# A change to a kernel

A Trainium2 kernel in Tile. Each change is traced through the code before it is run; then its result is given, and at the end why.

## The inputs

From the reference program:

~~~python
D_MODEL = 1024
BATCH = 1
SEQ = 256
DEPTH = 2
PLE_DIM = 256
MIX_WIDTH = 256
N_BRANCH = 4
S5_WIDTH = MIX_WIDTH
S5_GROUP = 16
S5_GROUPS = S5_WIDTH // S5_GROUP
S5_STATE = 64
MLA_HEADS = 4
MLA_NOPE = 64
MLA_ROPE = 32
MLA_V = 64
MLA_Q_LORA = 192
MLA_KV_LORA = 128
Q_BLOCK = 128
HG_HEADS = 4
HG_K = 64
HG_V = 64
HG_CHUNK = 16
RET_HEADS = 4
RET_K = 64
RET_V = 64
RET_CHUNK = 64
D_FF = 3584
N_EXPERTS = 8
TOP_K = 2
D_FF_EXPERT = 3584
MOE_BLOCK = 128
N_DENSE = (DEPTH + 1) // 2
N_MOE = DEPTH // 2
ROPE_BASE = 10000.0
EPS = 1e-5
NEG_INF = -1e30
ALPHA = (2 * DEPTH) ** 0.25
BETA = (8 * DEPTH) ** -0.25
IN_SPLITS = (S5_WIDTH, MLA_Q_LORA, MLA_KV_LORA, MLA_ROPE,
             HG_HEADS * HG_K, HG_HEADS * HG_K, HG_HEADS * HG_V, HG_HEADS * HG_V,
             RET_HEADS * RET_K, RET_HEADS * RET_K, RET_HEADS * RET_V, RET_HEADS * RET_V,
             N_BRANCH * D_MODEL)
D_IN = sum(IN_SPLITS)
kernel_name = 'hybrid_gated_s5_mla_hgrn2_retnet_deepnorm'
~~~

The reference program's inputs, by name, type and shape:

~~~text
x: float32 [1, 256, 1024]
p: float32 [2, 1, 256, 256]
positions: int32 [1, 256]
w_in: float32 [2, 1024, 6752]
s5_a_re: float32 [2, 16, 64]
s5_a_im: float32 [2, 16, 64]
s5_log_dt: float32 [2, 16]
s5_b_re: float32 [2, 16, 64, 16]
s5_b_im: float32 [2, 16, 64, 16]
s5_c_re: float32 [2, 16, 16, 64]
s5_c_im: float32 [2, 16, 16, 64]
s5_d: float32 [2, 256]
s5_w_glu: float32 [2, 256, 256]
mla_q_norm: float32 [2, 192]
mla_kv_norm: float32 [2, 128]
mla_w_uq: float32 [2, 192, 384]
mla_w_ukv: float32 [2, 128, 512]
hg_lb_raw: float32 [2, 256]
hg_norm: float32 [2, 256]
ret_gn_g: float32 [2, 256]
ret_gn_b: float32 [2, 256]
w_branch: float32 [2, 4, 256, 1024]
w_o: float32 [2, 1024, 1024]
ln1_g: float32 [2, 1024]
ln1_b: float32 [2, 1024]
ff_w_gate: float32 [1, 1024, 3584]
ff_w_up: float32 [1, 1024, 3584]
ff_w_down: float32 [1, 3584, 1024]
moe_router: float32 [1, 1024, 8]
moe_w_gate: float32 [1, 8, 1024, 3584]
moe_w_up: float32 [1, 8, 1024, 3584]
moe_w_down: float32 [1, 8, 3584, 1024]
ple_w_gate: float32 [2, 1024, 1024]
ple_w_proj: float32 [2, 256, 1024]
ln2_g: float32 [2, 1024]
ln2_b: float32 [2, 1024]
~~~

## The kernel

This version passes the check below. Parts that the changes do not touch are left out, as marked.

~~~python
import math
from contextlib import ExitStack
import numpy as np
import concourse.bass as bass
import concourse.tile as tile
from concourse import mybir
from concourse._compat import with_exitstack
F32 = mybir.dt.float32
F32R = mybir.dt.float32r
I32 = mybir.dt.int32
U8 = mybir.dt.uint8
AF = mybir.ActivationFunctionType
OP = mybir.AluOpType
PSUM = bass.MemoryType.PSUM
AX = mybir.AxisListType
P = 128
T = 256
NT = 2
D = 1024
KD = D // P
DEPTH = 2
# ... lines 22 to 76 left out
def tile_trunk(ctx, tc, x, p, positions, w_in, s5_a_re, s5_a_im, s5_log_dt, s5_b_re, s5_b_im, s5_c_re, s5_c_im,
# ... lines 78 to 82 left out
    V, G_, S, PE = nc.vector, nc.gpsimd, nc.scalar, nc.tensor
# ... lines 84 to 86 left out
    wp = ctx.enter_context(tc.tile_pool(name="wp", bufs=1))
# ... lines 88 to 90 left out
    ph = {}
# ... lines 92 to 95 left out
    def mm_bank(name):
        return ps.tile([P, 512], F32, tag="mm", bufs=4, name=name)
    def ax_bank(name):
        return ps.tile([P, 512], F32, tag="ax", bufs=4, name=name)
    def tmp(name, shape=None):
        return ph["pool"].tile(shape or [P, 512], F32, tag="t2", bufs=ph["t2"], name=name)
    class Stream:
# ... lines 103 to 116 left out
                raw = slot[0].tile([P, src.shape[1], src.shape[2]], F32, tag=slot[1], bufs=slot[2], name="raw")
# ... lines 118 to 128 left out
        def ahead(self, upto):
            while self.split < min(upto, len(self.pieces)):
# ... lines 131 to 144 left out
            self.used += 1
            return r
# ... lines 147 to 152 stand in the diff
        return [(slice(r, r + per), ALL) for r in range(0, n, per)]
    side = []
    def start_side(gen):
        side.append([gen, 0])
        return side[-1]
# ... lines 158 to 167 left out
    def drain_side(s_, what=""):
        n = 0
        while s_ in side:
            step_side(s_)
            n += 1
        if n and dbg is not None:
            print("drained", what, n)
    def mm3(o, ah, al, bh, bl, start, stop):
        PE.matmul(o, ah, bh, start=start, stop=False)
        PE.matmul(o, ah, bl, start=False, stop=False)
        PE.matmul(o, al, bh, start=False, stop=stop)
# ... lines 179 to 239 left out
    def setup(ready, pad):
# ... lines 241 to 294 left out
        V.tensor_scalar(ctab, hh, 1.0, None, op0=OP.add)
# ... lines 296 to 306 left out
        V.tensor_tensor(near, zc, z, op=OP.is_equal)
        V.copy_predicated(em, near, ser)
        yield 1
        nre, nim, den, t1, t2 = (small(n) for n in ("nre", "nim", "den", "t1", "t2"))
        V.tensor_scalar(mag, em, 1.0, None, op0=OP.add)
# ... lines 312 to 338 left out
        cmul(V, pw(5), pw(4), pw(4), t1, t2)
        V.tensor_mul(mag, mag, mag)
        cmul(G_, (rtc[:, :, 1], rts[:, :, 1]), (u2c, u2s), (u2c, u2s), u1, u2)
        G_.memset(rtc[:, :, 0:1], 1.0)
        G_.memset(rts[:, :, 0:1], 0.0)
        yield 1
        cmul(V, pw(6), pw(5), pw(4), t1, t2)
        cmul(V, pw(7), pw(5), pw(5), t1, t2)
        for j, k in ((2, 4), (1, 5), (0, 6)):
            G_.tensor_copy(pwr[:, :, j], pwr[:, :, k])
            G_.tensor_copy(pwi[:, :, j], pwi[:, :, k])
        sq = [const.tile([P, 16, 1], F32, name=n) for n in ("sqc", "sqs")]
        rt1, rt2 = (pad[:, n:n + 512].rearrange("p (g m) -> p g m", g=16) for n in (0, 512))
        for j in range(1, 6):
            m = 1 << j
            h = m >> 1
            cmul(G_, sq, (rtc[:, :, h:h + 1], rts[:, :, h:h + 1]), (rtc[:, :, h:h + 1], rts[:, :, h:h + 1]),
                 rt1[:, :, 0:1], rt2[:, :, 0:1])
            bc = [q.to_broadcast([P, 16, m]) for q in sq]
# ... lines 358 to 364 stand in the diff
        bb = pad[:, 0:512].rearrange("p (n g c) -> p n g c", n=4, g=8)
# ... lines 366 to 369 left out
        bmt = pad[:, 512:1024].rearrange("p (n g h c) -> p n g h c", n=2, g=8, h=2)
        bm = [bmt[:, n] for n in range(2)]
        for o, (x0, x1), op in ((0, (b0, b1), OP.subtract), (1, (b1, b0), OP.add)):
# ... lines 373 to 379 left out
        c0t = pad[:, 1024:1280].rearrange("p (n h s) -> p n h s", n=2, h=2)
        c1t = pad[:, 1280:1792].rearrange("p (n h g s) -> p n h g s", n=2, h=2, g=2)
        for n, src in enumerate((s5_c_re, s5_c_im)):
            c0, c1 = c0t[:, n], c1t[:, n]
            nc.sync.dma_start(c0, dr(src, i * 16384, [[64, P], [8192, 2], [1, 64]]))
            for g in range(2):
# ... lines 386 to 393 stand in the diff
        for o, (a, ax), (b, bx), op in (
                (s5v[0], (px(pwr, 0), bmx[0]), (px(pwi, 0), bmx[1]), OP.subtract),
                (s5v[1], (px(pwr, 0), bmx[1]), (px(pwi, 0), bmx[0]), OP.add)):
            eng.tensor_tensor(o, a, ax, op=OP.mult)
            eng.tensor_tensor(w, b, bx, op=OP.mult)
# ... lines 399 to 411 stand in the diff
            S.copy(cx.rearrange("p g c -> p (g c)"), cp[:, 0:256])
# ... lines 413 to 435 stand in the diff
                (s5q[1], (px(pwr, 4), cmx[2]), (px(pwi, 4), cmx[0]), OP.subtract)):
            eng.tensor_tensor(o, a, ax, op=OP.mult)
            eng.tensor_tensor(w, b, bx, op=OP.mult)
            yield 2
# ... lines 440 to 448 stand in the diff
                          start=True, stop=True)
            S.copy(toep[:, :, 2 * b2:2 * b2 + 2, :], tb.rearrange("p (b g c) -> p g b c", b=2, g=8))
        s5.update(q=s5q, vt=vt, toep=toep, dec=dec, c=rtc[:, gs, :], s=rts[:, gs, :], d=d_col(i))
    def split_out(hi, lo, src, scale=None):
# ... lines 453 to 455 left out
        else:
            S.activation(hi, src, AF.Copy, scale=scale)
            V.scalar_tensor_tensor(lo, src, scale, hi.bitcast(F32), op0=OP.mult, op1=OP.subtract)
    def new_parts():
        return [act.tile([P, KD, T], F32R, tag=t, bufs=1, name=t) for t in ("xh", "xl")]
    def channel_parts(src, tt, hi, lo):
        tsl = slice(tt * P, tt * P + P)
        for h in range(2):
            tp = ax_bank("xtp")
            for k in range(4):
                PE.transpose(tp[:, k * P:(k + 1) * P], src[:, tt, (4 * h + k) * P:(4 * h + k + 1) * P], ident)
            split_out(hi[:, 4 * h:4 * h + 4, tsl], lo[:, 4 * h:4 * h + 4, tsl], tp.rearrange("p (k t) -> p k t", k=4))
    def rsqrt_eps(ap, scale, n):
        G_.tensor_scalar(ap, ap, scale, EPS, op0=OP.mult, op1=OP.add)
# ... lines 470 to 483 left out
    def gain_rows(g_d, b_d, i):
        gb = ph["pool"].tile([P, 2, D], F32, tag="gb", bufs=1, name="gb")
# ... lines 486 to 488 left out
    def proj_tok(hi, lo, key, n, name, pieces=4, by_tile=False):
# ... lines 490 to 510 left out
    def proj_feat(hi, lo, key, nf, name):
        banks = [mm_bank(name) for _ in range(nf // 2)]
        per = 8 // nf
        for q in range(KD // per):
            wh, wl = ws.take(*key, q // 2)
            for r in range(per):
                kk = per * q + r
                for f in range(nf):
                    o = banks[f // 2][:, (f % 2) * T:(f % 2 + 1) * T]
                    fs = slice(f * P, f * P + P)
                    mm3(o, wh[:, r, fs], wl[:, r, fs], hi[:, kk, :], lo[:, kk, :],
                        kk == 0 and f % 2 == 0, kk == KD - 1 and f % 2 == 1)
# ... lines 523 to 528 stand in the diff
    def s5_mixer(i, up, s5, res):
        while "q" not in s5:
            yield 1
        ud = tmp("ud").rearrange("p (g a) -> p g a", g=8)
        G_.tensor_tensor(ud, up, s5["d"][:, :, None].to_broadcast([P, 8, 64]), op=OP.mult)
        wps = [ax_bank("s5w0"), ax_bank("s5w1")]
        for g in range(8):
            for r in range(2):
                PE.matmul(wps[r][:, 64 * g:64 * g + 64], s5["vt"][r][:, g, :], up[:, g, :], start=True, stop=True)
        c2, s2 = (s5[k].rearrange("p g a -> p (g a)") for k in "cs")
# ... lines 539 to 545 left out
        G_.tensor_tensor(zc_, zc_, zd, op=OP.subtract)
        dec = s5["dec"].rearrange("p g a -> p (g a)")
        wr, wi = tmp("wr"), tmp("wi")
        V.tensor_tensor_scan(wr, dec, za, 0.0, op0=OP.mult, op1=OP.add)
        yield 1
        V.tensor_tensor_scan(wi, dec, zc_, 0.0, op0=OP.mult, op1=OP.add)
# ... lines 552 to 574 left out
        V.tensor_scalar(y2, y2, 0.044715, 1.0, op0=OP.mult, op1=OP.add)
# ... lines 576 to 578 left out
        V.scalar_tensor_tensor(ya, y2, 1.0, ya, op0=OP.add, op1=OP.mult)
        yt = f2(tmp("yt"))
        y4v = ya.rearrange("p (g a) -> p g a", g=8)
        for b in range(4):
            for q in range(4):
                dst = yt[32 * q:32 * q + 32].rearrange("p j (a b) -> p j a b", b=4)[:, :, :, b]
                src = y4v[32 * b:32 * b + 32, q::4, :]
                if (b + q) % 2:
                    S.activation(dst, src, AF.Copy, scale=0.5)
                else:
                    V.tensor_scalar(dst, src, 0.5, None, op0=OP.mult)
# ... lines 590 to 592 left out
        zps = ax_bank("s5z")
        for j in range(2):
            for k in range(2):
                PE.matmul(zps[:, 256 * j:256 * j + 256], glu[:, k, P * j:P * j + P], yt[:, k, :], start=k == 0, stop=k == 1)
        sg = tmp("sg")
# ... lines 598 to 603 stand in the diff
    def s5_input(ups):
        up = tmp("up", [P, 8, 64])
        for b in range(4):
            for q in range(4):
                dst = up[32 * b:32 * b + 32, q::4, :]
                src = ups[32 * q:32 * q + 32, :].rearrange("p (j a b) -> p j a b", j=2, b=4)[:, :, :, b]
                if (b + q) % 2:
                    S.copy(dst, src)
                else:
                    V.tensor_copy(dst, src)
        return up
    def tok_to_y(src, name, scale=None):
        tp = ax_bank(name)
        for f in range(2):
            for tt in range(NT):
                PE.transpose(tp[:, f * T + tt * P:f * T + tt * P + P], src[:, tt, f * P:f * P + P], ident)
        hi, lo = y_parts(name)
        split_out(hi.rearrange("p f t -> p (f t)"), lo.rearrange("p f t -> p (f t)"), tp, scale)
        return hi, lo
    def row_bcast(src, i, name):
        t = ph["pool"].tile([P, 256], F32, tag="rowb", bufs=3, name=name)
        nc.sync.dma_start(t, dr(src, i * 256, [[0, P], [1, 256]]))
        return t
    def silu2(ps_ap, name):
        t = sm.tile([P, 256], F32, tag="silu", bufs=2, name=name)
        S.activation(t, ps_ap, AF.Tanh, scale=0.5)
        o = ph["pool"].tile([P, 256], F32, tag="gate", bufs=4, name=name + "g")
# ... lines 631 to 643 stand in the diff
        S.activation(l1, e, AF.Ln, bias=1.0)
        for f in range(2):
# ... lines 646 to 661 stand in the diff
        for L in range(2):
            for c in range(n):
                for h in range(2):
                    hs = slice(64 * h, 64 * h + 64)
                    o = banks[h][:, (L * n + c) * P:(L * n + c + 1) * P]
# ... lines 667 to 674 stand in the diff
        idb = ident[:, None, :].to_broadcast([P, 4, P])
# ... lines 676 to 679 left out
        for j in range(8):
            m = 1 << j
            vw = lambda t: t.rearrange("p (n h m) -> p n h m", h=2, m=m)
            E, X = tmp("hgE"), tmp("hgX")
            S.activation(vw(E)[:, :, 1, :], vw(pm)[:, :, 1, :], AF.Exp)
            if j:
                S.activation(vw(E)[:, :, 0, :], vw(sm_)[:, :, 0, :], AF.Exp)
            V.tensor_mul(vw(X)[:, :, 1, :], vw(E)[:, :, 1, :], vw(q)[:, :, 1, :])
            if j:
                V.tensor_mul(vw(X)[:, :, 0, :], vw(E)[:, :, 0, :], vw(k)[:, :, 0, :])
            else:
                V.tensor_copy(vw(X)[:, :, 0, :], vw(k)[:, :, 0, :])
            if j < 7:
                V.tensor_tensor(vw(sm_)[:, :, 0, :], vw(sm_)[:, :, 0, :],
                                vw(pm)[:, :, 1, m - 1:m].to_broadcast([P, 256 // m, m]), op=OP.add)
                V.tensor_tensor(vw(pm)[:, :, 1, :], vw(pm)[:, :, 1, :],
# ... lines 696 to 709 left out
        while "v" not in late:
            yield 1
        v, gates = late["v"], late["g"]
# ... lines 713 to 717 left out
        for tt in range(NT):
            G_.tensor_tensor(gates[tt], gates[tt], ng, op=OP.mult)
# ... lines 720 to 725 left out
        V.tensor_tensor(o8, o8, ss[:, :, None].to_broadcast([P, 8, 64]), op=OP.mult)
# ... lines 727 to 732 stand in the diff
        for h in range(4):
# ... lines 734 to 740 left out
    def rope(dst, src, cos, sin, shape, half):
        n = shape[1] * shape[2] * shape[3]
        a, b = tmp("ropa"), tmp("ropb")
# ... lines 744 to 751 stand in the diff
            r = tmp("rrope")
# ... lines 753 to 755 left out
            rs.append(r)
# ... lines 757 to 763 stand in the diff
                PE.transpose(tp[:, c * P:(c + 1) * P], rs[tt][:, c * P:(c + 1) * P], ident)
            S.copy(rT[:, :, tt * P:(tt + 1) * P], tp.rearrange("p (c t) -> p c t", c=4))
        yield 1
        qT, kT = rT[:, 0:2, :], rT[:, 2:4, :]
        A = [tmp("rA%d" % h, [P, 4, P]) for h in range(2)]
        off = [ph["pool"].tile([P, 2, P], F32, tag="O%d" % h, bufs=1, name="rO%d" % h) for h in range(2)]
        bk = heads_scores(kT, qT, (T0, T1), (T0, T1), "rs")
# ... lines 771 to 775 left out
        bk = heads_scores(kT, qT, (T0,), (T1,), "ro")
        for h in range(2):
            V.tensor_tensor(off[h], bk[h][:, 0:256].rearrange("p (l t) -> p l t", l=2), dm(C_DOFF, h), op=OP.mult)
        gg, gb = row_bcast(ret_gn_g, i, "rgg"), row_bcast(ret_gn_b, i, "rgb")
        yield 1
        while "v" not in late:
            yield 1
        v, gates = late["v"], late["g"]
# ... lines 784 to 786 left out
        V.tensor_reduce(mu, o8, axis=AX.X, op=OP.add)
# ... lines 788 to 790 left out
        V.tensor_tensor(x8, o8, mu[:, :, None].to_broadcast([P, 8, 64]), op=OP.subtract)
        S.activation(sqv, xc, AF.Square)
        gbs = [ph["pool"].tile([P, 256], F32, tag="gateb", bufs=2, name="rgbt") for _ in range(NT)]
        for tt in range(NT):
            G_.tensor_tensor(gbs[tt], gates[tt], gb, op=OP.mult)
            G_.tensor_tensor(gates[tt], gates[tt], gg, op=OP.mult)
# ... lines 797 to 802 left out
        for tt in range(NT):
            xs = xc[:, tt * 256:tt * 256 + 256]
# ... lines 805 to 810 stand in the diff
        uq = t3("uq", [P, 2, 384])
# ... lines 812 to 820 left out
        G_.tensor_scalar(ms[:, :, 0], ms[:, :, 0], 1.0 / 192, None, op0=OP.mult)
        G_.tensor_scalar(ms[:, :, 1], ms[:, :, 1], 1.0 / 128, None, op0=OP.mult)
# ... lines 823 to 833 left out
        ta, tb = ax_bank("mta"), ax_bank("mtb")
# ... lines 835 to 841 left out
        V.tensor_scalar(cT[0:64, 1, :], tb[0:64, 0:T], qg_col(i)[1], None, op0=OP.mult)
# ... lines 843 to 845 left out
        for tt in range(NT):
            tsl = slice(tt * P, tt * P + P)
            qp = ax_bank("mqp")
# ... lines 849 to 857 left out
        for tt in range(NT):
            kp = ax_bank("mkp")
            PE.matmul(kp, cT[:, 2, tt * P:tt * P + P], ukv, start=True, stop=True)
            k4 = kp.rearrange("p (h d) -> p h d", h=4)
            S.copy(ks[:, tt, :, 0:64], k4[:, :, 0:64])
# ... lines 863 to 870 stand in the diff
                for h in range(4):
                    PE.transpose(tp[0:96, h * P:(h + 1) * P], src[:, tt, h, :], ident)
                S.copy(dst[0:96, :, tt * P:tt * P + P], tp[0:96, :].rearrange("p (h t) -> p h t", h=4))
# ... lines 874 to 879 left out
        for tt, hs in units:
            n = (tt + 1) * P
            sp = ax_bank("msc")
            for c, h in enumerate(hs):
                PE.matmul(sp[:, c * n:(c + 1) * n], qT[0:96, h, tt * P:tt * P + P], kT[0:96, h, 0:n], start=True, stop=True)
            sc = tmp("msc")
            scv = sc.rearrange("p (c n) -> p c n", n=n)
            mk = cst[:, C_ATT + T - n:C_ATT + T]
# ... lines 888 to 895 left out
        for (tt, hs), sc in zip(units, scs):
            wt = tmp("mwt")
            tp = ax_bank("mwp")
            for c in range(4):
                PE.transpose(tp[:, c * P:(c + 1) * P], sc[:, c * P:(c + 1) * P], ident)
            S.copy(wt, tp)
            yield 1
            o = ax_bank("mo")
# ... lines 904 to 910 left out
        V.reciprocal(rv, rv)
# ... lines 912 to 917 stand in the diff
        last = None
        for e in units:
# ... lines 920 to 933 left out
    def plan(i):
# ... lines 935 to 970 left out
        else:
            for c in range(2):
                ple(c)
            plan_ffn(ws.add, range(NE), moe_w_gate, moe_w_up, moe_w_down,
# ... lines 975 to 987 stand in the diff
            g = []
            for tt in range(NT):
                S.copy(v[:, tt, :], b[tt][:, 0:256])
# ... lines 991 to 1003 stand in the diff
        pump()
        c = proj_tok(xh, xl, ("c", i), 352, "pc")
        cs = ph["pool"].tile([P, NT, 352], F32, tag="cs", bufs=1, name="cs")
        for tt in range(NT):
            S.copy(cs[:, tt, :], c[tt][:, 0:352])
        gens[1] = start_side(mla_mixer(i, cs, res))
        pump()
        qk = proj_tok(xh, xl, ("qk", i), 512, "pqk")
        gens[3] = start_side(ret_mixer(i, ret_rope(qk), rl, res))
        pump()
        val_gate(("vg", i), rl)
        flat = lambda t, b: t[:, 2 * b:2 * b + 2, :].rearrange("p f t -> p (f t)")
        thg = {}
        def gates(n):
            other = len(thg) % 2
            thg[n] = (act if other else ph["pool"]).tile([P, KD, T], F32, tag="pr" if other else "thg", bufs=1, name="thg")
            for h in range(2):
                g = proj_feat(xh, xl, (("g", n, h), i), 4, "pgt")
# ... lines 1022 to 1026 left out
        def branch(n, first=False, last=False):
            drain_side(gens[n], "mixer %d of layer %d" % (n, i))
            y = res[n]
            dump("y%s%d" % ("abcd"[n], i), y[0].bitcast(F32))
            if first:
                drain_side(first_, "S5 matrices")
                acc.append(act.tile([P, KD, T], F32, tag="x", bufs=1, name="acc"))
            if last:
                parts.extend(new_parts())
            for h in range(2):
                wh, wl = ws.take("br", n, i)
                for b in range(2):
                    o = mm_bank("pbr")
                    for f in range(2):
                        fs = slice((2 * b + f) * P, (2 * b + f + 1) * P)
                        for kk in range(2):
                            mm3(o[:, f * T:(f + 1) * T], wh[:, kk, fs], wl[:, kk, fs], y[0][:, kk, :], y[1][:, kk, :],
# ... lines 1044 to 1047 left out
                    else:
                        V.scalar_tensor_tensor(tv, tv, 1.0, o, op0=OP.add, op1=OP.mult)
                        (V if last else G_).tensor_tensor(av, av, tv, op=OP.add)
# ... lines 1051 to 1056 stand in the diff
        branch(o[0], True)
        gates(o[2])
# ... lines 1059 to 1071 left out
    def ln_parts(src, add, gb, todo, banks, fill=None):
# ... lines 1073 to 1087 left out
    def out_proj(i, mh, ml):
        xt = load_x(i)
        gb = gain_rows(ln1_g, ln1_b, i)
        pt = tmp("pt", [P, NT, 256])
        nc.sync.dma_start(pt, dr(p, i * T * 256, [[256, P], [256 * P, NT], [1, 256]]))
        pj = ph["pool"].tile([P, NT, D], F32, tag="pj", bufs=1, name="pj")
        banks = [[mm_bank("pta") for _ in range(2)] for _ in range(NT)]
        todo, late = [], 2
# ... lines 1096 to 1122 left out
        xh, xl = ln_parts(xt, add, gb, todo, banks, fill)
        pr = act.tile([P, NT, D], F32, tag="pr", bufs=1, name="pr")
        G_.tensor_scalar(pr, xt, ALPHA, None, op0=OP.mult)
# ... lines 1126 to 1141 left out
    def ffn(units, nt, before, down_end, after=None):
# ... lines 1143 to 1163 left out
        def hidden():
            return [ph["pool"].tile([P, 4, nt * P], F32R, tag="ht" + t, bufs=2, name="ht" + t) for t in "hl"]
        def up_tok(u, j):
            bk = {}
            hi, lo = u["x"]
            for w in ("fg", "fu"):
                bk[w] = mm_bank("pff")
# ... lines 1171 to 1180 left out
            def turn():
                yield 1
                tp = mm_bank("ftp")
                for c in range(4):
                    PE.transpose(tp[:, c * P:(c + 1) * P], g[:, c * P:(c + 1) * P], ident)
# ... lines 1186 to 1191 stand in the diff
                u["acc"] = [[ax_bank("pdn") for _ in range(2)] for _ in range(nt)]
            todo, late = [], 2 if last and nt > 1 else 0
            for c in range(4):
                kk = 4 * j + c
                w = u["take"]("fd", j, c // 2, further=c <= 4 - late)
                lh, ll = (t[:, c, :] for t in h2)
                if c >= 4 - late:
                    todo.append(((lh, ll), w, kk == 0, kk == 27))
                    continue
                for tt in range(nt):
                    tsl = slice(tt * P, tt * P + P)
# ... lines 1203 to 1209 stand in the diff
        for n, u in enumerate(units):
            for j in range(7):
# ... lines 1212 to 1215 left out
                if after:
# ... lines 1217 to 1223 stand in the diff
        def add(tt, h, b):
# ... lines 1225 to 1231 stand in the diff
        l = i // 2
        wr = ph["pool"].tile([P, KD, NE], F32, tag="wr", bufs=1, name="wr")
        nc.sync.dma_start(wr, dr(moe_router, l * D * NE, [[NE, P], [NE * P, KD], [1, NE]]))
        wrh, wrl = (ph["pool"].tile([P, KD, NE], F32R, tag="wr" + t, bufs=1, name="wr" + t) for t in "hl")
# ... lines 1236 to 1239 left out
        def route():
# ... lines 1241 to 1243 left out
            lp, lq = ax_bank("lp"), ax_bank("lq")
            for kk in range(KD):
                mm3(lp[0:8, 0:T], wrh[:, kk, :], wrl[:, kk, :], xh[:, kk, :], xl[:, kk, :], kk == 0, kk == KD - 1)
            lgt = tmp("lgt")
            S.copy(lgt[0:8, 0:T], lp[0:8, 0:T])
# ... lines 1249 to 1280 left out
        def prepare(pcol, scol, wcol, e):
# ... lines 1282 to 1296 left out
            tp = ax_bank("ohp")
# ... lines 1298 to 1324 left out
        drain_side(r_, "route")
# ... lines 1326 to 1332 left out
        def before(e, j):
            if j == 0:
                drain_side(state["p"], "preparation of %d" % e)
# ... lines 1336 to 1341 left out
        drain_side(es[-1]["side"], "last")
        many = nc.values_load(cnt[0:1, 0:1], min_val=0, max_val=T)
        with tc.If(many > P):
# ... lines 1345 to 1348 left out
            with tc.For_i(0, NE, 1) as ei:
# ... lines 1350 to 1361 left out
                drain_side(start_side(prepare(lambda tt: now[:, 0, tt:tt + 1], lambda tt: now[:, 1, tt:tt + 1],
                                              lambda tt: now[:, 2, tt:tt + 1], e_)))
                ffn([e_], 1, lambda n, j: None, down_end)
                drain_side(e_["side"])
    for i in range(DEPTH):
# ... lines 1367 to 1369 left out
    ws.start(1, 2)
# ... lines 1371 to 1396 stand in the diff
            moe(i, xt, xh, xl, pj, pr)
            for tt in range(NT):
                normalize(pr, tt, row_stats(pr, tt), gb)
                nc.sync.dma_start(out[0, tt * P:(tt + 1) * P, :], pr[:, tt, :])
        dump("x2_%d" % i, pr)
        pool.__exit__(None, None, None)
    _ms.__exit__(None, None, None)
# ... lines 1404 to 1408 left out
def kernel(**inputs):
# ... lines 1410 to 1412 left out
    from concourse import mybir as _mybir
    from concourse.bass_utils import run_bass_kernel_spmd as _run
# ... lines 1415 to 1429 left out
~~~

## The check

Each version is built for the chip and then run in the instruction-level simulator with its race detector on. The run must end, and the outputs must be finite and agree with the reference within bounds. A version can fail by a data race, a semaphore race, a deadlock, NaN or inf, wrong values, a read of memory that it has not written, or a refusal by the build. The simulator fills memory that was never written with NaN and refuses most reads of bytes that still belong to an earlier tile. Tile gives a tile its slot at its first write; tiles of one tag take their slots in the order in which the code first writes them, while other ready work may be reordered; a deadlock over slots is found when the kernel is built. The race detector takes semaphore waits and drains, with what follows from them, as order. Queue order serves between TensorE's matmuls and transposes, except in the row-tile case below; on another engine it does not order a compute instruction's write after an earlier compute instruction's read, whatever the distance. It also counts as data races, when nothing orders them, two engines on one PSUM bank and 32-partition quadrant, reads included; two matmuls from different row tiles of one tiling mode into one bank and quadrant; and two Pool instructions in which different Q7 cores both read or both write the same 16 partitions, the cores being counted from each operand's start partition. A wait on an engine's compute instruction covers its earlier compute instructions. Most reads of SBUF or PSUM bytes last written under another tensor's name are refused, padding included.

## Change 1, to the kernel above

~~~diff
--- before.py
+++ after.py
@@ -147,6 +147,7 @@
         def next(self):
             self.ahead(self.used + HL_BUFS)
     RAW_BUFS, HL_BUFS, MORE_BUFS = 3, 3, 4
+    T2 = 14
     ws = Stream()
     ALL = slice(None)
     def halves(n, per):
@@ -358,7 +359,7 @@
             cmul(G_, (rtc[:, :, m:2 * m], rts[:, :, m:2 * m]), (rtc[:, :, 0:m], rts[:, :, 0:m]), bc,
                  rt1[:, :, 0:m], rt2[:, :, 0:m])
             yield 2 if j < 5 else 3
-    def s5_setup(i, s5, pad):
+    def s5_setup(i, s5, pad, bank, turn):
         eng = G_
         gs = slice(8 * i, 8 * i + 8)
         small8 = [P, 8, 16]
@@ -386,8 +387,8 @@
                 eng.tensor_scalar(c1[:, :, g, :], c0, m16[:, g:g + 1], None, op0=OP.mult)
             c1s.append(c1)
         yield 2
-        s5v = [ph["pool"].tile([P, 8, 4, 32], F32, tag="t4", bufs=3, name=n) for n in ("s5vr", "s5vi")]
-        w = ph["pool"].tile([P, 8, 4, 32], F32, tag="t4", bufs=3, name="s5w")
+        s5v = [ph["pool"].tile([P, 8, 4, 32], F32, tag="t4", bufs=ph["t4"], name=n) for n in ("s5vr", "s5vi")]
+        w = ph["pool"].tile([P, 8, 4, 32], F32, tag="t4", bufs=ph["t4"], name="s5w")
         px = lambda a, j: a[:, gs, j:j + 4][:, :, :, None].to_broadcast([P, 8, 4, 32])
         mx = lambda a: a[:, :, None, :].to_broadcast([P, 8, 4, 32])
         bmx = [mx(b.rearrange("p g h c -> p g (h c)")) for b in bm]
@@ -399,13 +400,14 @@
             yield 2
             eng.tensor_tensor(o, o, w, op=op)
             yield 1
-        dec = tmp("dec", [P, 8, 64])
+        dec = s5p.tile([P, 8, 64], F32, tag="dec", bufs=1, name="dec")
         eng.tensor_copy(dec, mag[:, gs][:, :, None].to_broadcast([P, 8, 64]))
         eng.memset(dec[:, :, 0:1], 0.0)
         yield 2
+        yield from turn()
         cm = []
         for n, c1 in enumerate(c1s):
-            cp = ax_bank("cp")
+            cp = bank("cp")
             for h in range(2):
                 PE.transpose(cp[:, h * P:(h + 1) * P], c1[:, h].rearrange("p g s -> p (g s)"), ident)
             cx = pad[:, 256 * n:256 * n + 256].rearrange("p (g c) -> p g c", g=8)
@@ -413,23 +415,25 @@
             cm.append(cx)
         cn = pad[:, 1024:1280].rearrange("p (g c) -> p g c", g=8)
         eng.tensor_scalar(cn, cm[1], -1.0, None, op0=OP.mult)
-        vt = [ph["pool"].tile([P, 8, P], F32, tag=n, bufs=1, name=n) for n in ("s5tr", "s5ti")]
+        vt = [s5p.tile([P, 8, P], F32, tag=n, bufs=1, name=n) for n in ("s5tr", "s5ti")]
         yield 1
         for r in range(2):
+            yield from turn()
             for h in range(2):
-                tp = ax_bank("vtp")
+                tp = bank("vtp")
                 for g in range(4):
                     PE.transpose(tp[:, g * P:(g + 1) * P], s5v[r][:, 4 * h + g].rearrange("p r c -> p (r c)"), ident)
                 S.copy(vt[r][:, 4 * h:4 * h + 4, :].rearrange("p g s -> p (g s)"), tp)
             yield 1
-        kp = ax_bank("kp")
+        yield from turn()
+        kp = bank("kp")
         for g in range(8):
             o = kp[:, 32 * g:32 * g + 32]
             PE.matmul(o, s5v[0][:, g].rearrange("p r c -> p (r c)"), cm[0][:, g], start=True, stop=False)
             PE.matmul(o, s5v[1][:, g].rearrange("p r c -> p (r c)"), cn[:, g], start=False, stop=True)
         kr = pad[:, 1792:2048]
         S.copy(kr, kp[:, 0:256])
-        s5q = [ph["pool"].tile([P, 8, 4, 32], F32, tag=n, bufs=1, name=n) for n in ("s5qr", "s5qi")]
+        s5q = [s5p.tile([P, 8, 4, 32], F32, tag=n, bufs=1, name=n) for n in ("s5qr", "s5qi")]
         cmx = [mx(c) for c in (cm[0], cm[1], cn)]
         for o, (a, ax), (b, bx), op in (
                 (s5q[0], (px(pwr, 4), cmx[0]), (px(pwi, 4), cmx[1]), OP.subtract),
@@ -440,9 +444,10 @@
             eng.tensor_tensor(o, o, w, op=op)
             yield 1
         yield 1
-        toep = ph["pool"].tile([P, 8, 4, 32], F32, tag="s5to", bufs=1, name="toep")
+        toep = s5p.tile([P, 8, 4, 32], F32, tag="s5to", bufs=1, name="toep")
+        yield from turn()
         for b2 in range(2):
-            tb = ax_bank("tb")
+            tb = bank("tb")
             for b in range(2):
                 bb = 2 * b2 + b
                 PE.matmul(tb[:, 256 * b:256 * b + 256], cst[:, C_E + 32 * (3 - bb):C_E + 32 * (3 - bb) + P], kr,
@@ -523,6 +528,9 @@
             if q < KD // per - 1:
                 pump()
         return banks
+    def y_turn(n):
+        while ORDER.index(n) >= ph["branches"] + 2:
+            yield 1
     def y_parts(name):
         return [ph["pool"].tile([P, 2, T], F32R, tag="y" + q, bufs=2, name=name + q) for q in "hl"]
     f2 = lambda t: t.rearrange("p (f t) -> p f t", f=2)
@@ -598,6 +606,7 @@
         S.activation(sg, zps, AF.Tanh, scale=0.5)
         yield 1
         V.scalar_tensor_tensor(sg, sg, 1.0, yt.rearrange("p f t -> p (f t)"), op0=OP.add, op1=OP.mult)
+        yield from y_turn(0)
         hi, lo = y_parts("ya")
         split_out(hi.rearrange("p f t -> p (f t)"), lo.rearrange("p f t -> p (f t)"), sg, 0.5)
         res[0] = (hi, lo)
@@ -631,13 +640,14 @@
         V.scalar_tensor_tensor(o, t, 1.0, ps_ap, op0=OP.add, op1=OP.mult)
         return o
     def hgrn_in(i, qps, fps):
+        own = act.tile([P, 4, 512], F32, tag="pr", bufs=1, name="hg")
+        q, k, pm = (own[:, n] for n in range(3))
         xm, e = tmp("xm"), tmp("hge")
         th_ = tmp("hgt")
         V.tensor_scalar(xm, fps, -1.0, 40.0, op0=OP.mult, op1=OP.min)
         S.activation(th_, qps, AF.Tanh, scale=0.5)
         over = tmp("over")
         V.scalar_tensor_tensor(over, fps, -1.0, xm, op0=OP.mult, op1=OP.subtract)
-        q = tmp("hgq")
         V.scalar_tensor_tensor(q, th_, 1.0, qps, op0=OP.add, op1=OP.mult)
         S.activation(e, xm, AF.Exp)
         l1, l2 = tmp("l1"), tmp("l2")
@@ -646,16 +656,14 @@
             fs = slice(f * T, f * T + T)
             S.activation(l2[:, fs], e[:, fs], AF.Ln, bias=1.0, scale=lb[:, 2 * i + f:2 * i + f + 1])
         V.tensor_sub(xm, xm, l1)
-        k = tmp("hgk")
         S.activation(k, xm, AF.Exp)
-        pm = tmp("hgp")
         V.tensor_sub(pm, l2, l1)
         for f in range(2):
             fs = slice(f * T, f * T + T)
             V.tensor_scalar(k[:, fs], k[:, fs], lbk[:, 2 * i + f:2 * i + f + 1], None, op0=OP.mult)
             V.scalar_tensor_tensor(pm[:, fs], over[:, fs], lbz[:, 2 * i + f:2 * i + f + 1], pm[:, fs],
                                    op0=OP.mult, op1=OP.add)
-        return q, k, pm
+        return q, k, pm, own[:, 3]
     def heads_scores(lhs, rhs, lhs_sl, rhs_sl, name):
         banks = [ax_bank(name + "0"), ax_bank(name + "1")]
         n = len(lhs_sl)
@@ -667,8 +675,7 @@
                     PE.matmul(o, lhs[hs, L, lhs_sl[c]], rhs[hs, L, rhs_sl[c]], start=True, stop=True)
         return banks
     T0, T1 = slice(0, P), slice(P, 2 * P)
-    def hgrn_mixer(i, q, k, pm, late, res):
-        sm_ = tmp("hgs")
+    def hgrn_mixer(i, q, k, pm, sm_, late, res):
         G_.memset(sm_, 0.0)
         A = [tmp("hgA%d" % h, [P, 4, P]) for h in range(2)]
         off = None
@@ -727,6 +734,7 @@
         for tt in range(NT):
             V.tensor_mul(ob[:, tt * 256:tt * 256 + 256], ob[:, tt * 256:tt * 256 + 256], gates[tt])
         yield 1
+        yield from y_turn(2)
         res[2] = tok_to_y(ob.rearrange("p (a c) -> p a c", a=2), "yc", 0.5)
     def heads_out(A, off, v, name):
         o = ax_bank(name)
@@ -744,8 +752,8 @@
         vw = lambda t: t[:, 0:n].rearrange("p (h c d) -> p h c d", c=2, d=half)
         V.tensor_tensor(vw(a), src, cos, op=OP.mult)
         V.tensor_tensor(vw(b), src, sin, op=OP.mult)
-        G_.tensor_tensor(dst[:, :, 0, :], vw(a)[:, :, 0, :], vw(b)[:, :, 1, :], op=OP.subtract)
-        G_.tensor_tensor(dst[:, :, 1, :], vw(a)[:, :, 1, :], vw(b)[:, :, 0, :], op=OP.add)
+        V.tensor_tensor(dst[:, :, 0, :], vw(a)[:, :, 0, :], vw(b)[:, :, 1, :], op=OP.subtract)
+        V.tensor_tensor(dst[:, :, 1, :], vw(a)[:, :, 1, :], vw(b)[:, :, 0, :], op=OP.add)
     def ret_rope(qkps):
         rs = []
         for tt in range(NT):
@@ -757,7 +765,7 @@
         return rs
     def ret_mixer(i, rs, late, res):
         yield 2
-        rT = ph["pool"].tile([P, 4, T], F32, tag="t4", bufs=3, name="rT")
+        rT = ph["pool"].tile([P, 4, T], F32, tag="t4", bufs=ph["t4"], name="rT")
         for tt in range(NT):
             tp = ax_bank("rtp")
             for c in range(4):
@@ -805,6 +813,7 @@
             V.tensor_mul(xs, xs, gates[tt])
             V.tensor_add(xs, xs, gbs[tt])
         yield 1
+        yield from y_turn(3)
         res[3] = tok_to_y(xc.rearrange("p (a c) -> p a c", a=2), "yd", 0.5)
     def mla_mixer(i, cn, res):
         t3 = lambda name, shape: ph["pool"].tile(shape, F32, tag="t3", bufs=3, name=name)
@@ -863,8 +872,8 @@
             G_.tensor_copy(ks[:, tt, :, 64:96], kpe[:, tt, None, :].to_broadcast([P, 4, 32]))
             S.copy(vs[:, tt, :].rearrange("p (h d) -> p h d", h=4), k4[:, :, 64:128])
         yield 1
-        qT = ph["pool"].tile([P, 4, T], F32, tag="t4", bufs=3, name="mqT")
-        kT = ph["pool"].tile([P, 4, T], F32, tag="t4", bufs=3, name="mkT")
+        qT = ph["pool"].tile([P, 4, T], F32, tag="t4", bufs=ph["t4"], name="mqT")
+        kT = ph["pool"].tile([P, 4, T], F32, tag="t4", bufs=ph["t4"], name="mkT")
         for src, dst in ((qs, qT), (ks, kT)):
             for tt in range(NT):
                 tp = ax_bank("mtp")
@@ -912,6 +921,7 @@
         o8 = ob.rearrange("p (a d) -> p a d", a=8)
         V.tensor_tensor(o8, o8, rv[:, :, None].to_broadcast([P, 8, 64]), op=OP.mult)
         yield 1
+        yield from y_turn(1)
         res[1] = tok_to_y(ob.rearrange("p (a c) -> p a c", a=2), "yb")
     ORDER = (2, 1, 3, 0)
     def plan_ffn(add, units, wg, wu, wd, r_in, r_out, extra=None):
@@ -975,13 +985,12 @@
                      lambda w, e, r, k, c, n: rows(w, (l * NE + e) * D + r * P, k, c, n, FF),
                      lambda w, e, r, k, c, n: rows(w, (l * NE + e) * FF + r * P, k, c, n, D),
                      lambda e, j: ple(LATE_GATE[e, j]) if (e, j) in LATE_GATE else None)
-    def mixers(i, xh, xl, ready):
-        s5, res, hl, rl = {}, {}, {}, {}
+    def mixers(i, xh, xl, s5, ready):
+        res, hl, rl = {}, {}, {}
         def prepare_s5():
             pad = act.tile([P, 2048], F32, tag="x", bufs=1, name="pad")
-            if i == 0:
-                yield from setup(ready, pad)
-            yield from s5_setup(i, s5, pad)
+            yield from setup(ready, pad)
+            yield from s5_setup(0, s5, pad, ax_bank, lambda: ())
         def val_gate(key, late, by_tile=False):
             b = proj_tok(xh, xl, key, 512, "pvg", by_tile=by_tile)
             v = tmp("hv", [P, NT, 256])
@@ -991,13 +1000,12 @@
                 g.append(silu2(b[tt][:, 256:512], "sg%d" % tt))
             late.update(v=v, g=g)
             pump()
-        first_ = start_side(prepare_s5())
+        first_ = start_side(prepare_s5()) if i == 0 else None
         val_gate(("ig", i), hl, True)
         qf = proj_feat(xh, xl, ("qf", i), 4, "pqf")
         while "lb" not in ready:
             step_side(first_)
-        q, k, pm = hgrn_in(i, qf[0], qf[1])
-        gens = {2: start_side(hgrn_mixer(i, q, k, pm, hl, res))}
+        gens = {2: start_side(hgrn_mixer(i, *hgrn_in(i, qf[0], qf[1]), hl, res))}
         pump()
         u = proj_feat(xh, xl, ("u", i), 2, "pu")
         gens[0] = start_side(s5_mixer(i, s5_input(u[0]), s5, res))
@@ -1051,6 +1059,7 @@
                     if last:
                         split_out(flat(parts[0], 2 * h + b), flat(parts[1], 2 * h + b), av, 0.5)
                 pump()
+            ph["branches"] += 1
         o = ORDER
         gates(o[0])
         gates(o[1])
@@ -1186,6 +1195,7 @@
                 split_out(*h2, tp.rearrange("p (c t) -> p c t", c=4))
             return h2, start_side(turn())
         def down(u, j, h2, side_, last):
+            ph["spare"] = False
             if side_:
                 drain_side(side_, "turn")
             if j == 0:
@@ -1203,7 +1213,9 @@
                     for h in range(2):
                         hs = slice(512 * h, 512 * h + 512)
                         mm3(u["acc"][tt][h], lh[:, tsl], ll[:, tsl], w[0][:, 0, hs], w[1][:, 0, hs], kk == 0, kk == 27)
+                ph["spare"] = c in (0, 1)
                 pump()
+            ph["spare"] = False
             if j == 6:
                 down_end(u, todo)
         pending = None
@@ -1217,7 +1229,7 @@
                     after(n, j)
                 pending = now
         down(*pending, True)
-    def dense(i, xh, xl, pj, pr, gb):
+    def dense(i, xh, xl, pj, pr, gb, s5):
         for c in range(4):
             ple_quarter(i, c, xh, xl, pj, pr)
         res = []
@@ -1225,7 +1237,12 @@
             hs = slice(512 * h, 512 * h + 512)
             V.tensor_add(pr[:, tt, hs], pr[:, tt, hs], b)
         def end(u, todo):
+            drain_side(s5_, "S5 matrices")
             res.extend(ln_parts(pr, add, gb, todo, u["acc"]))
+        def turn():
+            while not ph["spare"]:
+                yield 1
+        s5_ = start_side(s5_setup(i + 1, s5, ph["pool"].tile([P, 2048], F32, tag="pad", bufs=1, name="pad"), mm_bank, turn))
         ffn([dict(x=(xh, xl), take=lambda w, *k, **kw: ws.take(w, 0, *k, **kw))], NT, lambda n, j: None, end)
         return res
     def moe(i, xt, xh, xl, pj, pr):
@@ -1371,26 +1388,30 @@
     ws.start(1)
     small_loads(nc.sync)
     ws.start()
-    ready = set()
+    ready, s5 = set(), {}
+    s5_pool = tc.tile_pool(name="s5", bufs=1)
+    s5p = s5_pool.__enter__()
     xh, xl = new_parts()
     for tt in range(NT):
         channel_parts(x0, tt, xh, xl)
-    _ms = tc.manual_schedule(engines={mybir.EngineType.Pool, mybir.EngineType.PE})
+    _ms = tc.manual_schedule(engines={mybir.EngineType.Pool, mybir.EngineType.DVE})
     _ms.__enter__()
     for i in range(DEPTH):
         pool = tc.tile_pool(name="mix%d" % i, bufs=1)
-        ph.update(pool=pool.__enter__(), t2=15)
-        mh, ml = mixers(i, xh, xl, ready)
+        ph.update(pool=pool.__enter__(), t2=T2, t4=3, branches=0)
+        mh, ml = mixers(i, xh, xl, s5, ready)
         assert not side
         pool.__exit__(None, None, None)
+        if i == DEPTH - 1:
+            s5_pool.__exit__(None, None, None)
         pool = tc.tile_pool(name="ffn%d" % i, bufs=1)
-        ph.update(pool=pool.__enter__(), t2=4)
+        ph.update(pool=pool.__enter__(), t2=4, t4=3, spare=False)
         if i == DEPTH - 1:
             ws.grow(ph["pool"], MORE_BUFS)
         xt, xh, xl, pj, pr, gb = out_proj(i, mh, ml)
         dump("x1_%d" % i, xt)
         if i % 2 == 0:
-            xh, xl = dense(i, xh, xl, pj, pr, gb)
+            xh, xl = dense(i, xh, xl, pj, pr, gb, s5)
             for tt in range(NT):
                 nc.sync.dma_start(x_mid[tt * P:(tt + 1) * P, :], pr[:, tt, :])
         else:
~~~

### Trace

1. The hunks in order.
- `T2 = 14`: tag "t2" in the mixer pool goes from 15 to 14 slots.
- `s5_setup` takes `bank` and `turn`; "t4" bufs come from `ph["t4"]`; `dec`, `vt`, `s5q`, `toep` move to a new pool `s5p`; four `yield from turn()` points precede the PSUM groups.
- `y_turn(n)`: each mixer's `y_parts` ("yh"/"yl", 2 slots) waits on `ph["branches"]`.
- `hgrn_in`: `q`, `k`, `pm`, `sm_` become quarters of one `act` tile, tag "pr", 1 slot.
- `rope`: two GpSimd ops move to VectorE.
- "t4" bufs renamed in `ret_mixer` and `mla_mixer`, value 3.
- `mixers`: `s5` is passed in; `first_` is None for layer 1.
- `down`: sets `ph["spare"]`.
- `dense`: starts `s5_setup(i + 1, ...)` on "mm" banks with a new 8 KiB `pad` in the ffn pool.
- Main: pool "s5" opened and closed; the manual schedule covers Pool and DVE instead of Pool and PE.

2. Does `first_ = None` break the trace in layer 1? `while "lb" not in ready` is skipped, since `ready` was filled in layer 0. `drain_side(first_, ...)` tests `while s_ in side`; `side` holds lists, so None is absent and the loop does not run.

3. Does the shared `s5` dict hand layer 1 stale tiles? `s5.update(...)` is the last statement of `s5_setup`, and `end` calls `drain_side(s5_, ...)` at `j == 6`, before layer 1 is traced. The dict then holds the layer-1 tiles, with `gs = slice(8, 16)`. The layer-0 tiles of `s5p` are last read in `s5_mixer(0)`, so the single slots are free. `mag`, `pwr`, `rtc` were already read by layer 1 from a different mixer pool than layer 0's, so they outlive the phase.

4. Can `turn` spin for ever in that drain? `down` sets `ph["spare"] = False` after its loop and then calls `down_end`; a generator still before a `turn()` would yield endlessly. Pumps with `spare` true: c = 0, 1 in each of 7 `down` calls, 14 in all; in the last, `late = 2` skips only c = 2, 3. The turns needed: `cp`, two for `vtp`, `kp`, `tb`, five. The yields before the first printed turn add to 2+3+3+2 = 10 plus those of lines 366 to 379; between `kp` and `tb` there are 7 units. How `pump` weighs yields (lines 158 to 167) is left out. Every block also pumps in the up projections, and all but the last at c = 2, 3, so the units advance outside the windows, and the generator starts before block 0. The count leaves ample room.

5. Do the "mm" allocations of the side deadlock? "mm" has 4 slots. In `ffn` the four "ax" banks are the accumulators, `u["acc"]` being 2×2 for `nt = 2`, which explains the switch. At `down(j)` the up-projection banks of block j+1 are already written, and their readers need no later "mm" tile in the printed lines; the `up` variant for `nt = 2` (lines 1143 to 1163) is left out. Each side group allocates at most 2 tiles (`cp` n = 0, 1; `tp` h = 0, 1; `tb` b2 = 0, 1), and each is evacuated by `S.copy` before the next yield. Here a new "mm" tile of the side waits only on earlier-written tiles whose readers were traced before it.

6. PSUM flags in `kp`: each g opens with `start=True` and closes with the next matmul, g = 0 on columns 0:32 through g = 7 on 224:256. With PE no longer in the manual schedule, could g+1's start fall between g's pair? The Trainium skill, "PSUM — Partial Sum Buffer", states that a second `first_mm` clears the bits of the whole bank, which would turn the add into an overwrite. All 16 matmuls write one tile in one bank, and Tile's bank-level tracking keeps same-bank TensorE writes in queue order; the same holds for `proj_feat`, whose `f % 2 == 1` group relies on following the `f % 2 == 0` start.

7. Tag "pr", one slot of 8 KiB. `own` is 4×512×4 = 8192 bytes, equal to `thg` (8×256×4) and `pr` (2×1024×4). Order of first writes in layer 0: `own`, then `thg[1]` from `gates(o[1])` (`other = 1`), later the fourth gate tile, then `pr`. `gates(o[1])` is traced before `branch(o[0], True)` drains the HGRN mixer. If `own` were still read in instructions traced after `thg[1]`'s first write and depending on it, a cycle would form. `own` is read only in the `for j in range(8)` loop, as far as printed; that side starts after the second projection and is pumped through `u`, `c`, `qk`, `vg` and `gates(o[0])`. The writer of `thg` is left out (lines 1022 to 1026). Under DVE program order a VectorE writer traced before the loop's end would hang; with five projection phases of pumps between, the eight trips finish first on any sensible pump rate.

8. Layer 1's `own` takes the slot of `pr` from `dense`, last read by `ln_parts` and `dma_start(x_mid..., pr...)`. Neither depends on layer-1 work, so the slot frees. All four quarters are written under the name "hg" before reading: `q` by `scalar_tensor_tensor`, `k` by `Exp`, `pm` by `tensor_sub`, `sm_` by `G_.memset`.

9. `y_turn` with `ORDER = (2, 1, 3, 0)`: mixers 2 and 1 (indices 0, 1) pass at `branches = 0`; mixer 3 (index 2) passes at 1; mixer 0 (index 3) at 2. `branch(o[k])` drains its mixer with `branches = k`, and k ≥ k+2 is false, so the drain ends. At most two y pairs are live, matching `bufs=2`.

10. "t2" pressure: five long-lived tiles (`q`, `k`, `pm`, `sm_`, `dec`) leave the tag and one slot is removed, a net relief of four. A stalled mixer 0 holds `sg`, and mixer 3 holds `xc`, until `branch` runs; `branch` allocates no printed "t2" tile.

11. Space. `s5p` holds 2 + 2×4 + 2×4 + 4 = 22 KiB. The mixer pool loses 20 KiB of tags and 2 KiB of "t2", so that phase is unchanged. The ffn0 phase gains 22 + 8 (`pad`) + 12 ("t4") = 42 KiB. The mixer phase carried 13×2 = 26 KiB more in "t2" before (15 against 4 is 11 slots, 22 KiB, corrected), plus 20 KiB S5, 12 KiB "t4", 8 KiB "thg" and more, against ffn0's `pj` 8, `gb` 8, "ht" 2×2×4 = 16 KiB. ffn0 stays below the mixer phase. Pool "s5" closes after "mix1" and before "ffn1", in stack order, so `ws.grow` keeps its room.

12. `rope` on VectorE: inputs `a`, `b` are SBUF tiles starting at partition 0, fp32, legal; Tile adds the waits after the two preceding products.

13. Weighing. No printed line shows a certain fault. The open risks are a build deadlock from the shared "pr" slot or from DVE program order with PE now free, and space in ffn0. The riskiest new access is the side's use of "mm" banks inside `down`, closed by `ph["spare"] = c in (0, 1)` and the evacuation before each yield. The forecast is a pass, with deadlock the next most likely.

Verdict before the run: it passes the check (chance of passing: 57 in 100).

### Result

The version passed the check.

## Why change 1 passed

A near version deadlocked:

~~~text
DeadlockException: Deadlock detected!
Tile raw_1702 (needed by I-1703, InstDMACopy from kernel.py::120) is waiting for a slot of tag 'raw' (without tag= or offset=, a tile's tag is its name) of pool 'wp' (bufs=3); all of that tag's slots are held by raw_1430, raw_1518, raw_1617.
Tile ybh_1694 (needed by I-1696, InstActivation from kernel.py::454) is waiting for a slot of tag 'yh' of pool 'mix0' (bufs=2); all of that tag's slots are held by ych_1291, ydh_1568.
Tile whi_1793 (needed by I-1795, InstActivation from kernel.py::134) is waiting for a slot of tag 'hi' of pool 'wp' (bufs=3); all of that tag's slots are held by whi_1698, whi_1729, whi_1759.
[cut]
~~~

From that version to this one (the hunks that bear on the fault; 23 others are left out):

~~~diff
--- before.py
+++ after.py
@@ -441,7 +445,8 @@
             yield 1
         yield 1
-        toep = ph["pool"].tile([P, 8, 4, 32], F32, tag="s5to", bufs=1, name="toep")
+        toep = s5p.tile([P, 8, 4, 32], F32, tag="s5to", bufs=1, name="toep")
+        yield from turn()
         for b2 in range(2):
-            tb = ax_bank("tb")
+            tb = bank("tb")
             for b in range(2):
                 bb = 2 * b2 + b
@@ -524,4 +529,7 @@
                 pump()
         return banks
+    def y_turn(n):
+        while ORDER.index(n) >= ph["branches"] + 2:
+            yield 1
     def y_parts(name):
         return [ph["pool"].tile([P, 2, T], F32R, tag="y" + q, bufs=2, name=name + q) for q in "hl"]
@@ -647,7 +657,5 @@
             S.activation(l2[:, fs], e[:, fs], AF.Ln, bias=1.0, scale=lb[:, 2 * i + f:2 * i + f + 1])
         V.tensor_sub(xm, xm, l1)
-        k = tmp("hgk")
         S.activation(k, xm, AF.Exp)
-        pm = tmp("hgp")
         V.tensor_sub(pm, l2, l1)
         for f in range(2):
@@ -728,4 +735,5 @@
             V.tensor_mul(ob[:, tt * 256:tt * 256 + 256], ob[:, tt * 256:tt * 256 + 256], gates[tt])
         yield 1
+        yield from y_turn(2)
         res[2] = tok_to_y(ob.rearrange("p (a c) -> p a c", a=2), "yc", 0.5)
     def heads_out(A, off, v, name):
@@ -758,5 +766,5 @@
     def ret_mixer(i, rs, late, res):
         yield 2
-        rT = ph["pool"].tile([P, 4, T], F32, tag="t4", bufs=3, name="rT")
+        rT = ph["pool"].tile([P, 4, T], F32, tag="t4", bufs=ph["t4"], name="rT")
         for tt in range(NT):
             tp = ax_bank("rtp")
@@ -913,4 +922,5 @@
         V.tensor_tensor(o8, o8, rv[:, :, None].to_broadcast([P, 8, 64]), op=OP.mult)
         yield 1
+        yield from y_turn(1)
         res[1] = tok_to_y(ob.rearrange("p (a c) -> p a c", a=2), "yb")
     ORDER = (2, 1, 3, 0)
@@ -1218,5 +1230,5 @@
                 pending = now
         down(*pending, True)
-    def dense(i, xh, xl, pj, pr, gb):
+    def dense(i, xh, xl, pj, pr, gb, s5):
         for c in range(4):
             ple_quarter(i, c, xh, xl, pj, pr)
~~~

The tightest place is the tag "yh"/"yl", which `y_parts` allocates with `bufs=2` while four mixers run as side generators. The rule comes from the code and the check: a tile gets its slot at its first write, tiles of one tag are first written in code order, and a y pair is freed only by the `mm3` reads in `branch(n)`, which run in `ORDER = (2, 1, 3, 0)`.

The near version lacked `y_turn`; its engine schedule is not among the printed hunks. Its message shows `ybh_1694` waiting for a "yh" slot held by `ych_1291` and `ydh_1568`: mixer 3 wrote its pair before mixer 1. `branch(3)` frees `ydh` but comes after `branch(1)`, which needs `ybh`. The release of `ych` likely stalled too, because the weight stream ("hi", "raw") had stalled as well; the message is cut there.

In the passing version, `while ORDER.index(n) >= ph["branches"] + 2: yield 1` holds mixer 3 (index 2) until `ph["branches"] += 1` has run once, and mixer 0 (index 3) until it has run twice. A third pair is traced only after the branch that frees a slot. The original kernel had the same `bufs=2` without this guard; its Pool and PE schedule likely protected it. The simulator pass settles nothing about the chip.

The trace in hindsight. Step 9 decided it: it ran `y_turn` against `ORDER` and found at most two live y pairs for `bufs=2`. The last step ranked the "mm" banks as riskiest, whereas the near version's deadlock points to "yh". Step 9's "k ≥ k+2 is false" holds, since in the drain `ORDER.index(n)` and `ph["branches"]` both equal k. Step 7 is false in one detail, that `own` is read only in the `for j in range(8)` loop: printed lines of `hgrn_in` also read `k` and `pm` in place, but they are traced before the loop, so its conclusion stands. Steps 4, 5 and 7 rested on left-out lines (`pump`, the `nt = 2` up path, the writer of `thg`), step 6 on assumed TensorE ordering, step 11 on a partial sum. The pass settles, for the check, the "pr" slot, the `turn` drain and ffn0 space.

To carry over. When a change alters which engines keep program order while several interleaved generators allocate from one tag with few slots, check that the first writes of that tag follow the order in which their consumers free them, and that no more tiles are written than `bufs` before the first release is traced.
